# AdaLN modulation product: four weight tiles interleaved over PE column groups, with the row buffer and the row-to-column transposes laid out to match

A Trainium2 kernel in raw Bass, reviewed for correctness before it was run.

## The reference

~~~python
import math
import jax, jax.numpy as jnp
from jax import lax
import numpy as np
D_MODEL = 1024
BATCH = 1
SEQ = 128
DEPTH = 2
DEC_BATCH = 1
DEC_SEQ = 512
PAST_LEN = 128
GRID_W = 64
N_EVEN = (DEPTH + 1) // 2
N_ODD = DEPTH // 2
A_DIM = D_MODEL // 2
A_GROUPS = 4
A_GROUP_DIM = A_DIM // A_GROUPS
CHUNK = 128
B_DIM = D_MODEL // 2
B_CONV = 31
C_DIM = D_MODEL // 2
C_HEAD_DIM = 64
C_HEADS = C_DIM // C_HEAD_DIM
DECAY_LORA = 64
ICLR_LORA = 64
GATE_LORA = 128
GN_EPS = 64e-5
HEAD_DIM = 64
D_HEADS = (D_MODEL // 2) // HEAD_DIM
D_KV_HEADS = 2
D_Q_DIM = D_HEADS * HEAD_DIM
D_KV_DIM = D_KV_HEADS * HEAD_DIM
ROPE_AXIS_DIM = HEAD_DIM // 2
ROPE_THETA = 10000.0
Q_BLOCK = 128
D_FF = 2816
FFN_CONV = 3
EPS = 1e-6
kernel_name = 'hybrid_dit_gmlp_conformer_rwkv7_gqa_step'
def rmsnorm(x, g, eps=EPS):
    xf = x.astype(jnp.float32)
    y = xf * lax.rsqrt(jnp.mean(xf * xf, -1, keepdims=True) + eps)
    return (y * g.astype(jnp.float32)).astype(x.dtype)
def layernorm(x, g, b, eps=EPS):
    xf = x.astype(jnp.float32)
    xc = xf - jnp.mean(xf, -1, keepdims=True)
    y = xc * lax.rsqrt(jnp.mean(xc * xc, -1, keepdims=True) + eps)
    return (y * g.astype(jnp.float32) + b.astype(jnp.float32)).astype(x.dtype)
def adaln(x, g, shift, scale):
    return rmsnorm(x, g) * (1 + scale) + shift
def modulation(cvec, w_mod, b_mod):
    m = jax.nn.silu(cvec) @ w_mod + b_mod
    return jnp.split(m[:, None, :], 6, axis=-1)
def dwconv(x, w, b):
    k = w.shape[0]
    y = lax.conv_general_dilated(x, w[:, None, :].astype(x.dtype), window_strides=(1,),
                                 padding=[(k // 2, k // 2)],
                                 dimension_numbers=('NWC', 'WIO', 'NWC'),
                                 feature_group_count=x.shape[-1])
    return y + b.astype(x.dtype)
def token_shift_delta(x):
    xp = jnp.pad(x, ((0, 0), (1, 1), (0, 0)))
    return 0.5 * (xp[:, :-2] + xp[:, 2:]) - x
def grid_positions(n_tokens):
    rows = n_tokens // GRID_W
    row = jnp.repeat(jnp.arange(rows), GRID_W)
    col = jnp.tile(jnp.arange(GRID_W), rows)
    return row, col
def rope_axis(x, pos):
    half = x.shape[-1] // 2
    inv = ROPE_THETA ** (-jnp.arange(half, dtype=jnp.float32) / half)
    ang = pos.astype(jnp.float32)[:, None] * inv[None, :]
    cos = jnp.cos(ang)[None, :, None, :]
    sin = jnp.sin(ang)[None, :, None, :]
    x1, x2 = x[..., :half], x[..., half:]
    return jnp.concatenate([x1 * cos - x2 * sin, x1 * sin + x2 * cos], -1)
def rope2d(x):
    row, col = grid_positions(x.shape[1])
    xf = x.astype(jnp.float32)
    y = jnp.concatenate([rope_axis(xf[..., :ROPE_AXIS_DIM], row),
                         rope_axis(xf[..., ROPE_AXIS_DIM:], col)], -1)
    return y.astype(x.dtype)
def mixer_ab(h, w_in, w_out, v_g, v_b, ws, bs, conv_w, conv_b, norm_g):
    bsz, n, _ = h.shape
    z = h @ w_in
    za = jax.nn.gelu(z[..., :2 * A_DIM])
    u, v = za[..., :A_DIM], za[..., A_DIM:]
    v = layernorm(v, v_g, v_b).reshape(bsz, n // CHUNK, CHUNK, A_GROUPS, A_GROUP_DIM)
    v = jnp.einsum('gpq,bnqgc->bnpgc', ws, v) + bs.T[None, None, :, :, None]
    ya = u * v.reshape(bsz, n, A_DIM)
    zb = z[..., 2 * A_DIM:]
    glu = zb[..., :B_DIM] * jax.nn.sigmoid(zb[..., B_DIM:])
    yb = jax.nn.silu(rmsnorm(dwconv(glu, conv_w, conv_b), norm_g))
    return jnp.concatenate([ya, yb], -1) @ w_out
def wkv_scan(s0, r, w, k, v, kk, a, reverse):
    tm = lambda t: jnp.swapaxes(t, 0, 1)
    def step(s, inp):
        r_t, w_t, k_t, v_t, kk_t, a_t = inp
        sa = jnp.einsum('bhij,bhj->bhi', s, -kk_t)
        s = s * w_t[:, :, None, :] + sa[..., None] * (kk_t * a_t)[:, :, None, :] + v_t[..., None] * k_t[:, :, None, :]
        return s, jnp.einsum('bhij,bhj->bhi', s, r_t)
    s_fin, ys = lax.scan(step, s0, (tm(r), tm(w), tm(k), tm(v), tm(kk), tm(a)), reverse=reverse)
    return s_fin, tm(ys)
def rwkv_time_mix(h, r_p, k_p, v_p, s0_f, s0_b, mu_rkv, mu_wag, w0, w1, w2, a0, a1, a2,
                  g1, g2, k_k, k_a, r_k, ln_g, ln_b):
    bsz, n, _ = h.shape
    f32 = jnp.float32
    heads = lambda t: t.astype(f32).reshape(bsz, n, C_HEADS, C_HEAD_DIM)
    r = heads(r_p + token_shift_delta(r_p) * mu_rkv[0])
    k = heads(k_p + token_shift_delta(k_p) * mu_rkv[1])
    v = heads(v_p + token_shift_delta(v_p) * mu_rkv[2])
    dh = token_shift_delta(h)
    xw = h + dh * mu_wag[0]
    xa = h + dh * mu_wag[1]
    xg = h + dh * mu_wag[2]
    g = jax.nn.sigmoid(xg @ g1) @ g2
    kk = k * k_k.astype(f32).reshape(C_HEADS, C_HEAD_DIM)
    kk = kk * lax.rsqrt(jnp.sum(kk * kk, -1, keepdims=True) + 1e-12)
    k_a_h = k_a.astype(f32).reshape(C_HEADS, C_HEAD_DIM)
    def direction(d, s0, reverse):
        logw = -jax.nn.softplus(-(w0[d] + jnp.tanh(xw @ w1[d]) @ w2[d])) - 0.5
        decay = heads(jnp.exp(-jnp.exp(logw.astype(f32))))
        a = heads(jax.nn.sigmoid(a0[d] + (xa @ a1[d]) @ a2[d]))
        kd = k * (1 + (a - 1) * k_a_h)
        s_fin, y = wkv_scan(s0.astype(f32), r, decay, kd, v, kk, a, reverse)
        return y, kd, s_fin
    y_f, kd_f, s_f = direction(0, s0_f, False)
    y_b, kd_b, s_b = direction(1, s0_b, True)
    y = y_f + y_b
    yc = y - jnp.mean(y, -1, keepdims=True)
    yn = yc * lax.rsqrt(jnp.mean(yc * yc, -1, keepdims=True) + GN_EPS)
    yn = yn.reshape(bsz, n, C_DIM) * ln_g.astype(f32) + ln_b.astype(f32)
    bonus = jnp.sum(r * (kd_f + kd_b) * r_k.astype(f32), -1, keepdims=True) * v
    out = (yn + bonus.reshape(bsz, n, C_DIM)) * g.astype(f32)
    return out.astype(h.dtype), s_f, s_b
def gqa_attention(q, k, v):
    bsz, lq, nh, hd = q.shape
    grp = nh // D_KV_HEADS
    qb = (q * (hd ** -0.5)).reshape(bsz, lq // Q_BLOCK, Q_BLOCK, D_KV_HEADS, grp, hd)
    qb = jnp.moveaxis(qb, 1, 0)
    def block(qblk):
        s = jnp.einsum('bqkgd,blkd->bkgql', qblk, k, preferred_element_type=jnp.float32)
        p = jax.nn.softmax(s, axis=-1).astype(v.dtype)
        return jnp.einsum('bkgql,blkd->bqkgd', p, v)
    o = lax.map(block, qb)
    return jnp.moveaxis(o, 0, 1).reshape(bsz, lq, nh * hd)
def mixer_cd(h, w_in, w_out, s0_f, s0_b, ctx_k, ctx_v, cp, q_g, k_g, latent):
    bsz, n, _ = h.shape
    z = h @ w_in
    r_p, k_p, v_p, q, kd, vd = jnp.split(
        z, [C_DIM, 2 * C_DIM, 3 * C_DIM, 3 * C_DIM + D_Q_DIM, 3 * C_DIM + D_Q_DIM + D_KV_DIM], axis=-1)
    yc, s_f, s_b = rwkv_time_mix(h, r_p, k_p, v_p, s0_f, s0_b, *cp)
    q = rmsnorm(q.reshape(bsz, n, D_HEADS, HEAD_DIM), q_g)
    kd = rmsnorm(kd.reshape(bsz, n, D_KV_HEADS, HEAD_DIM), k_g)
    vd = vd.reshape(bsz, n, D_KV_HEADS, HEAD_DIM)
    if latent:
        q = rope2d(q)
        keys = jnp.concatenate([ctx_k.astype(kd.dtype), rope2d(kd)], axis=1)
        vals = jnp.concatenate([ctx_v.astype(vd.dtype), vd], axis=1)
    else:
        keys, vals = kd, vd
    yd = gqa_attention(q, keys, vals)
    out = jnp.concatenate([yc, yd], -1) @ w_out
    return out, kd, vd, s_f, s_b
def conv_ffn(h, w_up, cw, cb, w_down):
    z = dwconv(h @ w_up, cw, cb)
    return (jax.nn.silu(z[..., D_FF:]) * z[..., :D_FF]) @ w_down
def setup_inputs(seed: int = 0) -> dict:
    key = jax.random.key(seed)
    ks = iter(jax.random.split(key, 64))
    f32 = jnp.float32
    nrm = lambda shape, scale: jax.random.normal(next(ks), shape, f32) * scale
    lin = lambda shape: nrm(shape, shape[-2] ** -0.5)
    gain = lambda shape: 1.0 + nrm(shape, 0.02)
    uni = lambda shape: jax.random.uniform(next(ks), shape, f32)
    return {
        'x_prompt': nrm((BATCH, SEQ, D_MODEL), 1.0),
        'x_sample': nrm((DEC_BATCH, DEC_SEQ, D_MODEL), 1.0),
        'cache_k': nrm((DEC_BATCH, N_ODD, PAST_LEN, D_KV_HEADS, HEAD_DIM), 1.0),
        'cache_v': nrm((DEC_BATCH, N_ODD, PAST_LEN, D_KV_HEADS, HEAD_DIM), 1.0),
        'state_wkv_fwd': nrm((DEC_BATCH, N_ODD, C_HEADS, C_HEAD_DIM, C_HEAD_DIM), 0.5),
        'state_wkv_bwd': nrm((DEC_BATCH, N_ODD, C_HEADS, C_HEAD_DIM, C_HEAD_DIM), 0.5),
        'c': nrm((DEC_BATCH, D_MODEL), 1.0),
        'c_ctx': nrm((D_MODEL,), 1.0),
        'mod_w': lin((DEPTH, D_MODEL, 6 * D_MODEL)),
        'mod_b': nrm((DEPTH, 6 * D_MODEL), 0.02),
        'norm1_g': gain((DEPTH, D_MODEL)),
        'norm2_g': gain((DEPTH, D_MODEL)),
        'w_out': lin((DEPTH, D_MODEL, D_MODEL)),
        'ffn_up': lin((DEPTH, D_MODEL, 2 * D_FF)),
        'ffn_conv_w': nrm((DEPTH, FFN_CONV, 2 * D_FF), FFN_CONV ** -0.5),
        'ffn_conv_b': nrm((DEPTH, 2 * D_FF), 0.02),
        'ffn_down': lin((DEPTH, D_FF, D_MODEL)),
        'final_g': gain((D_MODEL,)),
        'ab_w_in': lin((N_EVEN, D_MODEL, 2 * A_DIM + 2 * B_DIM)),
        'a_vnorm_g': gain((N_EVEN, A_DIM)),
        'a_vnorm_b': nrm((N_EVEN, A_DIM), 0.02),
        'a_ws': nrm((N_EVEN, A_GROUPS, CHUNK, CHUNK), CHUNK ** -0.5),
        'a_bs': gain((N_EVEN, A_GROUPS, CHUNK)),
        'b_conv_w': nrm((N_EVEN, B_CONV, B_DIM), B_CONV ** -0.5),
        'b_conv_b': nrm((N_EVEN, B_DIM), 0.02),
        'b_norm_g': gain((N_EVEN, B_DIM)),
        'cd_w_in': lin((N_ODD, D_MODEL, 3 * C_DIM + D_Q_DIM + 2 * D_KV_DIM)),
        'c_mu_rkv': uni((N_ODD, 3, C_DIM)),
        'c_mu_wag': uni((N_ODD, 3, D_MODEL)),
        'c_w0': nrm((N_ODD, 2, C_DIM), 0.5),
        'c_w1': lin((N_ODD, 2, D_MODEL, DECAY_LORA)),
        'c_w2': lin((N_ODD, 2, DECAY_LORA, C_DIM)),
        'c_a0': nrm((N_ODD, 2, C_DIM), 0.1),
        'c_a1': lin((N_ODD, 2, D_MODEL, ICLR_LORA)),
        'c_a2': lin((N_ODD, 2, ICLR_LORA, C_DIM)),
        'c_g1': lin((N_ODD, D_MODEL, GATE_LORA)),
        'c_g2': lin((N_ODD, GATE_LORA, C_DIM)),
        'c_k_k': 0.85 + nrm((N_ODD, C_DIM), 0.02),
        'c_k_a': gain((N_ODD, C_DIM)),
        'c_r_k': nrm((N_ODD, C_HEADS, C_HEAD_DIM), 0.1),
        'c_ln_g': gain((N_ODD, C_DIM)),
        'c_ln_b': nrm((N_ODD, C_DIM), 0.02),
        'd_q_g': gain((N_ODD, HEAD_DIM)),
        'd_k_g': gain((N_ODD, HEAD_DIM)),
    }
def reference(x_prompt, x_sample, cache_k, cache_v, state_wkv_fwd, state_wkv_bwd, c, c_ctx,
              mod_w, mod_b, norm1_g, norm2_g, w_out, ffn_up, ffn_conv_w, ffn_conv_b, ffn_down, final_g,
              ab_w_in, a_vnorm_g, a_vnorm_b, a_ws, a_bs, b_conv_w, b_conv_b, b_norm_g,
              cd_w_in, c_mu_rkv, c_mu_wag, c_w0, c_w1, c_w2, c_a0, c_a1, c_a2, c_g1, c_g2,
              c_k_k, c_k_a, c_r_k, c_ln_g, c_ln_b, d_q_g, d_k_g):
    xc, xl = x_prompt, x_sample
    z0 = jnp.zeros((x_prompt.shape[0], C_HEADS, C_HEAD_DIM, C_HEAD_DIM), jnp.float32)
    new_k, new_v, new_sf, new_sb = [], [], [], []
    for layer in range(DEPTH):
        mc = modulation(c_ctx[None, :], mod_w[layer], mod_b[layer])
        ml = modulation(c, mod_w[layer], mod_b[layer])
        hc = adaln(xc, norm1_g[layer], mc[0], mc[1])
        hl = adaln(xl, norm1_g[layer], ml[0], ml[1])
        i = layer // 2
        if layer % 2 == 0:
            ab = (ab_w_in[i], w_out[layer], a_vnorm_g[i], a_vnorm_b[i], a_ws[i], a_bs[i],
                  b_conv_w[i], b_conv_b[i], b_norm_g[i])
            oc = mixer_ab(hc, *ab)
            ol = mixer_ab(hl, *ab)
        else:
            cp = (c_mu_rkv[i], c_mu_wag[i], c_w0[i], c_w1[i], c_w2[i], c_a0[i], c_a1[i], c_a2[i],
                  c_g1[i], c_g2[i], c_k_k[i], c_k_a[i], c_r_k[i], c_ln_g[i], c_ln_b[i])
            oc, kc, vc, sfc, sbc = mixer_cd(hc, cd_w_in[i], w_out[layer], z0, z0, None, None,
                                            cp, d_q_g[i], d_k_g[i], False)
            ol, _, _, _, _ = mixer_cd(hl, cd_w_in[i], w_out[layer], state_wkv_fwd[:, i], state_wkv_bwd[:, i],
                                      cache_k[:, i], cache_v[:, i], cp, d_q_g[i], d_k_g[i], True)
            new_k.append(kc)
            new_v.append(vc)
            new_sf.append(sfc.astype(x_prompt.dtype))
            new_sb.append(sbc.astype(x_prompt.dtype))
        xc = xc + mc[2] * oc
        xl = xl + ml[2] * ol
        ffn = (ffn_up[layer], ffn_conv_w[layer], ffn_conv_b[layer], ffn_down[layer])
        xc = xc + mc[5] * conv_ffn(adaln(xc, norm2_g[layer], mc[3], mc[4]), *ffn)
        xl = xl + ml[5] * conv_ffn(adaln(xl, norm2_g[layer], ml[3], ml[4]), *ffn)
    y_prompt = rmsnorm(xc, final_g)
    y_sample = rmsnorm(xl, final_g)
    return (y_prompt, y_sample, jnp.stack(new_k, axis=1), jnp.stack(new_v, axis=1),
            jnp.stack(new_sf, axis=1), jnp.stack(new_sb, axis=1))
_drawn_inputs = setup_inputs
def setup_inputs(seed=0):
    import zlib
    import numpy as np
    out = dict(_drawn_inputs(seed))
    spreads = {}
    factors = {'cache_k': 6.185,
     'cache_v': 5.403,
     'state_wkv_fwd': 8.0,
     'state_wkv_bwd': 8.0,
     'norm2_g': 3.278,
     'ffn_conv_b': 3.621,
     'final_g': 2.869,
     'a_vnorm_g': 7.013,
     'a_vnorm_b': 7.877,
     'a_bs': 7.314,
     'b_conv_b': 4.659,
     'b_norm_g': 7.761,
     'c_ln_g': 8.0,
     'c_ln_b': 8.0,
     'd_q_g': 8.0}
    for name, (base, spread) in spreads.items():
        noise = np.random.default_rng([zlib.crc32(name.encode()), seed]).standard_normal(out[name].shape)
        drawn = base * np.exp(spread * noise) if base else spread * noise
        out[name] = __import__('jax').numpy.asarray(drawn.astype(out[name].dtype))
    for name, factor in factors.items():
        out[name] = (out[name] * factor).astype(out[name].dtype)
    return out
~~~

## The kernel before

This version passed the check below.

Parts that the change does not touch are left out, as marked.

~~~python
from contextlib import ExitStack
import numpy as np
import concourse.bass as bass
from concourse import mybir
from concourse.alu_op_type import AluOpType as ALU
F32 = mybir.dt.float32
F32R = mybir.dt.float32r
ACT = mybir.ActivationFunctionType
AX = mybir.AxisListType
P = 128
D = 1024
KD = D // P
CTX, LAT = 128, 512
T = CTX + LAT
NT = T // P
HALF = T // 2
DEPTH = 2
AD = 512
KA = AD // P
TAPS = 31
PAD = TAPS // 2
GLU = PAD + CTX + PAD + LAT + PAD
CONV = GLU - 2 * PAD
FF = 2816
KF = FF // P
EPS = 1e-6
GN_EPS = 64e-5
HD = 64
HP = 4
C = 64
NC = T // C
NCC = CTX // C
HEADS = 8
FFU = 1 + CTX + 1 + LAT + 1
NARROW = KD * P
KH = KF // 2
DEEP = KH * P
SLOT = DEEP + 2 * NARROW
E_HALF = float(np.exp(-0.5))
CUTS = [(0, CTX, 0), (CTX, HALF, 1), (HALF, T, 1)]
GROUPS = [(0, CTX, 0), (CTX, T, 1)]
PAR = {}
# ... lines 43 to 52 left out
NPAR = _fields()
CONST = {"ident": 0, "ones": P, "head_ones": 2 * P, "rope_perm": 3 * P, "masks": 4 * P}
LEVELS = 6
ARENA = 37760
SCAN_STEPS = 49
SCAN_POOL = 12
# ... lines 59 to 75 left out
def build(nc, io):
    ctx = ExitStack()
    with ctx:
        def sb(name, shape, dt=F32):
            return ctx.enter_context(nc.sbuf_tensor(name, shape, dt))
        def sem(name):
            return ctx.enter_context(nc.semaphore(name))
# ... lines 83 to 86 left out
        amuls = [sb("amul%d" % layer, [P, 2, KD, 2]) for layer in range(DEPTH)]
        cvec = sb("cvec", [P, KD, 2])
        eps_c = sb("eps_c", [P, 4])
        wslot_at = -(-nc.sbuf_base // 32) * 32
# ... lines 91 to 94 left out
        ps = ctx.enter_context(nc.psum_tensor("ps", [P, 8, 512], F32))
        ident = const[:, 0:P]
        ones = const[:, P:2 * P]
        head_ones = const[:, 2 * P:3 * P]
# ... lines 99 to 133 left out
        split_pairs = {}
        tile_cols = {}
        def stream(dram, first, n, cols, split=False):
            base = sum(t[2] for t in tiles) // 2
            split_pairs[base] = sum(t[2] for t in tiles if t[4]) // 2
            tile_cols[base] = cols
            tiles.append((dram, first, n, cols, split))
            return base
        def take(pe, base, i, s):
            pe.wait_ge(w_in[s], i * 16 + 16 * (base + 1))
            pe.wait_ge(drained[s], i + base + 1)
        def have(eng, base, i, s):
            eng.wait_ge(product, i * 2 + 2 * base + s + 1)
        def tile_parts(base, s):
            return (d_hi[s], d_lo[s]) if tile_cols[base] == DEEP else (w_hi[s], w_lo[s])
        def product_of_parts(base, s, ks, k_all, hi, lo):
            wh, wl = tile_parts(base, s)
            for h in range(2):
                for kk in ks:
                    m = slice(kk * P, (kk + 1) * P)
                    t = slice(h * HALF, (h + 1) * HALF)
                    out = ps[:, 2 * s + h, 0:HALF]
                    nc.tensor.matmul(out, wh[:, m], hi[:, kk, t], start=(kk == 0), stop=False)
                    nc.tensor.matmul(out, wh[:, m], lo[:, kk, t], start=False, stop=False)
                    last = nc.tensor.matmul(out, wl[:, m], hi[:, kk, t], start=False, stop=(kk == k_all - 1))
            return last
        def take_parts(pe, base, i, s):
            pe.wait_ge(lo_ready, i * 2 + (2 * split_pairs[base] + s + 1))
            pe.wait_ge(drained[s], i + base + 1)
        def first_product(pe, base, k, hi, lo, chunk):
            take_parts(pe, base, 0, 0)
            for kk in range(k):
                chunk(kk)
                last = product_of_parts(base, 0, [kk], k, hi, lo)
            last.then_inc(product, 1)
        def project_parts_pe(pe, base, n, k, hi, lo, chunk=None):
            if chunk:
                first_product(pe, base, k, hi, lo, chunk)
                take_parts(pe, base, 0, 1)
                product_of_parts(base, 1, range(k), k, hi, lo).then_inc(product, 1)
            with pe.Fori(1 if chunk else 0, n // 2) as i:
                for s in range(2):
                    take_parts(pe, base, i, s)
                    product_of_parts(base, s, range(k), k, hi, lo).then_inc(product, 1)
        def tile_hi(act, base, i, s):
            act.wait_ge(w_in[s], i * 16 + 16 * (base + 1))
            act.wait_ge(product, i * 2 + (2 * base + s - 1))
            nc.scalar.activation(tile_parts(base, s)[0][:, :], wslot[:, s, 0:tile_cols[base]], ACT.Copy).then_inc(hi_ready, 1)
        def tile_lo(pool, base, i, s):
            wh, wl = tile_parts(base, s)
            pool.wait_ge(hi_ready, i * 2 + (2 * split_pairs[base] + s + 1))
            pool.tensor_tensor(wl[:, :], wslot[:, s, 0:tile_cols[base]], wh[:, :], ALU.subtract).then_inc(lo_ready, 1)
        def parts_act(act, base, n, use=None, then=None, st=None, per=0):
            with act.Fori(0, n // 2 - 1) as i:
                if st:
                    st.loop(i, per)
                for s in range(2):
                    tile_hi(act, base, i + 1, s)
                    if use:
                        use(i, s)
                if st:
                    st.end(n // 2 - 1)
            for s in range(2):
                if then is not None:
                    tile_hi(act, then, 0, s)
                if use:
                    use(n // 2 - 1, s)
        def parts_pool(pool, base, n, then=None, use=None):
            with pool.Fori(0, n // 2 - 1) as i:
                for s in range(2):
                    tile_lo(pool, base, i + 1, s)
                if use:
                    use(i)
            if then is not None:
                for s in range(2):
                    tile_lo(pool, then, 0, s)
            if use:
                use(n // 2 - 1)
        h = region(0, KD, T)
        sq = region(5120, KD, T)
        u = region(10240, KA, T)
        vtm = region(12800, NT, AD)
        glu = region(15360, KA, GLU)
        conv = region(18100, KA, CONV)
        ycat = region(20720, KD, T)
        wsT = region(25840, 4, P)
        vrow = region(26352, 2, AD)
        bsrow = region(27376, 4, T)
        sg = region(29936, T)
        lnst = region(30576, NT, 6)
        lnmv = region(30606, NT, 2)
        hid_hi, hid_lo = parts("hid_hi", 10240, KH, T), parts("hid_lo", 17280, KH, T)
        up = region(24320, 2, FFU)
        hid = region(27530, T)
        yv = region(25606, 2, FFU - 2)
        sil = region(26888, FFU - 2)
        h_hi, h_lo = parts("h_hi", 5120, KD, T), parts("h_lo", 31360, KD, T)
        h1_hi, h1_lo = parts("h1_hi", 21760, KD, T), parts("h1_lo", 32000, KD, T)
        y_hi, y_lo = parts("y_hi", 0, KD, T), parts("y_lo", 31360, KD, T)
        y1_hi, y1_lo = parts("y1_hi", 5120, KD, T), parts("y1_lo", 0, KD, T)
        mrow = region(31360, 48 * P)
        MOD_TILES = 24
        MOD_SLOTS = 4
        mod_ring = [region(at, MOD_SLOTS, KD * 256) for at in (10240, 0)]
        mod_in = [sem("mod_in%d" % s) for s in range(MOD_SLOTS)]
        mod_used, mod_read = sem("mod_used"), sem("mod_read")
        def modulation_first_sp(sp, layer):
            for s in range(MOD_SLOTS):
                sp.dma_start(mod_ring[layer][:, s, :], io["mod_w"][MOD_TILES * layer + s]).then_inc(mod_in[s], 16)
        def modulation_rest_sp(sp, layer):
            first = MOD_TILES * layer
            with sp.Fori(1, MOD_TILES // MOD_SLOTS) as i:
                for s in range(MOD_SLOTS):
                    sp.wait_ge(mod_used, i * MOD_SLOTS + (first + s + 1 - MOD_SLOTS))
                    sp.dma_start(mod_ring[layer][:, s, :], io["mod_w"][i * MOD_SLOTS + (first + s)]).then_inc(mod_in[s], 16)
        MOD_TURNS = MOD_TILES // MOD_SLOTS
        def modulation_tiles_pe(pe, layer, begin, end):
            first = MOD_TILES * layer
            with pe.Fori(begin, end) as i:
                for s in range(MOD_SLOTS):
                    pe.wait_ge(mod_in[s], i * 16 + (16 * first // MOD_SLOTS + 16))
                    pe.wait_ge(mod_read, i * MOD_SLOTS + (first + s + 1))
                    w = mod_ring[layer][:, s, :].rearrange("p (k m) -> p k m", k=KD)
                    for k in range(KD):
                        last = nc.tensor.matmul(ps[0:2, s, 0:256], cvec[:, k, :], w[:, k, :],
                                                start=(k == 0), stop=(k == KD - 1))
                    last.then_inc(mod_used, 1)
        def modulation_columns_pe(pe, layer):
            pe.wait_ge(mrow_ready, layer + 1)
            for j in range(48):
                last = nc.tensor.transpose(ps[:, 1, 2 * j:2 * j + 2], mrow[0:2, j * P:(j + 1) * P], ident[0:2, 0:2])
            last.then_inc(mcol_ready, 1)
        def modulation_act(act, layer, begin, end):
            first = MOD_TILES * layer
            with act.Fori(begin, end) as i:
                for s in range(MOD_SLOTS):
                    act.wait_ge(mod_used, i * MOD_SLOTS + (first + s + 1))
                    nc.scalar.activation(mrow[0:2, bass.ds(i * (256 * MOD_SLOTS) + s * 256, 256)], ps[0:2, s, 0:256],
                                         ACT.Copy).then_inc(mod_read, 1)
            if end == MOD_TURNS:
                act.drain().then_inc(mrow_ready, 1)
        def modulation_dve(dve, st, layer):
            dve.wait_ge(mcol_ready, layer + 1)
            mod, amul = mods[layer], amuls[layer]
            cols = ps[:, 1, 0:96].rearrange("p (j v) -> p j v", v=2)
            bias = par[:, PAR["mod_b"] + 48 * layer:PAR["mod_b"] + 48 * (layer + 1)]
            for v in range(2):
                st(nc.vector.tensor_tensor(mod[:, :, v], cols[:, :, v], bias, ALU.add))
            st.wait()
            for n, (name, at) in enumerate([("norm1", KD), ("norm2", 4 * KD)]):
                g = par[:, PAR[name] + KD * layer:PAR[name] + KD * (layer + 1)]
                for v in range(2):
                    st(nc.vector.scalar_tensor_tensor(out=amul[:, n, :, v], in0=mod[:, at:at + KD, v], scalar=1.0,
                                                      in1=g, op0=ALU.add, op1=ALU.mult))
        silu_ready, eps_ready = sem("silu_ready"), sem("eps_ready")
        mrow_ready, mcol_ready = sem("mrow_ready"), sem("mcol_ready")
        sq_ready, sum_ready, root_ready = sem("sq_ready"), sem("sum_ready"), sem("root_ready")
        xn_ready = sem("xn_ready")
        def warm(act, f):
            nc.scalar.activation(eps_c[:, 3:4], eps_c[:, 0:1], f)
        def squares_act(act, squares):
            for o, a in squares:
                last = nc.scalar.activation(o, a, ACT.Square)
            last.then_inc(sq_ready, 1)
        def root_act(act, turn, n, eps):
            warm(act, ACT.Sqrt)
            act.wait_ge(sum_ready, turn + 1)
            nc.scalar.activation(rs[:, :].rearrange("p (a b) -> p a b", a=2), pair(2), ACT.Sqrt, bias=eps_c[:, eps:eps + 1],
                                 scale=1.0 / (n * P)).then_inc(root_ready, 1)
        x_sq = region(36480, 2, T)
        x_squared = sem("x_squared")
        def square_of_x(act, base, i, s):
            act.wait_ge(drained[s], i + (base + 2))
            nc.scalar.activation(x_sq[:, s, :], x[:, i * 2 + s, :], ACT.Square).then_inc(x_squared, 1)
        def sum_of_x(pe, turn, i, s):
            pe.wait_ge(x_squared, i * 2 + (KD * turn + s + 1))
            for h in range(2):
                last = nc.tensor.matmul(ps[:, 4 + h, 0:HALF], ones, x_sq[:, s, h * HALF:(h + 1) * HALF],
                                        start=isinstance(i, int) and i == 0 and s == 0,
                                        stop=isinstance(i, int) and i == KD // 2 - 1 and s == 1)
            return last
        def last_product_pe(pe, base, k, hi, lo, turn, chunk):
            def tile(i, s):
                take_parts(pe, base, i, s)
                product_of_parts(base, s, range(k), k, hi, lo).then_inc(product, 1)
            first_product(pe, base, k, hi, lo, chunk)
            tile(0, 1)
            for s in range(2):
                sum_of_x(pe, turn, 0, s)
                tile(1, s)
            with pe.Fori(2, KD // 2) as i:
                for s in range(2):
                    sum_of_x(pe, turn, i - 1, s)
                    tile(i, s)
            for s in range(2):
                last = sum_of_x(pe, turn, KD // 2 - 1, s)
            last.then_inc(sum_ready, 1)
        def rms_pe(pe, turn, n):
            pe.wait_ge(sq_ready, turn + 1)
            for hh in range(2):
                for k in range(n):
                    last = nc.tensor.matmul(ps[:, 4 + hh, 0:HALF], ones, sq[:, k, hh * HALF:(hh + 1) * HALF],
                                            start=(k == 0), stop=(k == n - 1))
            last.then_inc(sum_ready, 1)
        def rms_dve(dve, st, turn):
            dve.wait_ge(root_ready, turn + 1)
            st(nc.vector.reciprocal(rs[:, :], rs[:, :]))
            st.wait()
        BY_ACT = (2, 4, 6)
        BY_POOL = 5
        BY_DVE = tuple(k for k in range(KD) if k not in BY_ACT)
        h_dve, h_act = sem("h_dve"), sem("h_act")
        def adaln_act(act, turn, n, hi):
            mod, amul = mods[turn // 2], amuls[turn // 2]
            for k in range(KD):
                if k in BY_ACT:
                    at = len(BY_ACT) * turn + BY_ACT.index(k) + 1
                    act.wait_ge(xn_ready, at)
                    for a, b, v in GROUPS:
                        last = nc.scalar.activation(h[:, k, a:b], h[:, k, a:b], ACT.Identity, scale=amul[:, n, k, v:v + 1],
                                                    bias=mod[:, 3 * KD * n + k, v:v + 1])
                    last.then_inc(h_act, 1)
                    act.wait_ge(h_act, at)
                else:
                    act.wait_ge(h_dve, len(BY_DVE) * turn + BY_DVE.index(k) + 1)
                nc.scalar.activation(hi[:, k, :], h[:, k, :], ACT.Copy).then_inc(src_hi, 1)
        def chunk_of_h(pe, turn):
            before = (KD - BY_POOL) * turn + KD * ((turn + 1) // 2)
            def chunk(kk):
                if kk < BY_POOL:
                    pe.wait_ge(src_lo["pool"], BY_POOL * turn + kk + 1)
                else:
                    pe.wait_ge(src_lo["dve"], before + kk - BY_POOL + 1)
            return chunk
        def chunk_of_ycat(pe, layer):
            before = (KD - BY_POOL) * (2 * layer + 1) + KD * layer
            return lambda kk: pe.wait_ge(src_lo["dve"], before + kk + 1)
        def source_hi(act, a, hi, ks):
            for k in ks:
                nc.scalar.activation(hi[:, k, :], a[:, k, :], ACT.Copy).then_inc(src_hi, 1)
        def source_lo(eng, who, turn, a, hi, lo, ks):
            for k in ks:
# ... lines 376 to 469 left out
        def ab_dve(dve, st):
# ... lines 471 to 500 left out
            with dve.Fori(0, TAPS - 1) as i:
                st.loop(i, KA)
                for k in range(KA):
                    st.wait(but=KA - 1)
                    st(nc.vector.scalar_tensor_tensor(
                        out=conv[:, k, :], in0=glu[:, k, bass.ds(i + 1, CONV)],
                        scalar=par[:, bass.ds(i * KA + (PAR["b_w"] + KA + k), 1)], in1=conv[:, k, :], op0=ALU.mult, op1=ALU.add))
                st.end(TAPS - 1)
            st.wait()
# ... lines 510 to 533 left out
        def yb_act(act, st, turn):
# ... lines 535 to 538 left out
            for k in range(KA):
# ... lines 540 to 542 left out
                act.wait_ge(yb_ready, k + 1)
                nc.scalar.activation(y_hi[:, KA + k, :], ycat[:, KA + k, :], ACT.Copy).then_inc(src_hi, 1)
        def yb_dve(dve, st, turn):
            source_lo(dve, "dve", KD, ycat, y_hi, y_lo, range(KA))
# ... lines 547 to 573 left out
        def ffn_act(act, st, layer):
            warm(act, ACT.Silu)
            for half in range(2):
                base, n0 = ffn[layer, half, "up"], KF * layer + KH * half
                cw, cb = PAR["conv_w"] + 6 * KF * layer + KH * half, PAR["conv_b"] + 2 * KF * layer + KH * half
                def use(i, s):
                    have(act, base, i, s)
                    act.wait_ge(hid_ready, i + (n0 + 1))
                    for a, b, v in CUTS:
                        last = nc.scalar.activation(up[:, s, 1 + a + v:1 + b + v], cut(s, a, b), ACT.Copy)
                    st(last)
                    st.wait()
                    act.sem_inc(drained[s], 1)
                    nc.scalar.activation(yv[:, s, :], up[:, s, 1:FFU - 1], ACT.Identity,
                                         scale=par[:, bass.ds(i + (cw + 2 * KF + s * KF), 1)],
                                         bias=par[:, bass.ds(i + (cb + s * KF), 1)]).then_inc(mid_ready, 1)
                    if s == 1:
                        act.wait_ge(tap_ready, i * 2 + (2 * n0 + 1))
# ... lines 592 to 596 left out
        def ffn_dve(dve, st, layer):
# ... lines 598 to 600 left out
            for half in range(2):
# ... lines 602 to 605 left out
                with dve.Fori(0, KH) as i:
                    st.loop(i, 2)
                    for s in range(2):
                        dve.wait_ge(mid_ready, i * 2 + (2 * n0 + s + 1))
                        st(nc.vector.scalar_tensor_tensor(out=yv[:, s, :], in0=up[:, s, 0:FFU - 2],
                                                          scalar=par[:, bass.ds(i + (cw + s * KF), 1)], in1=yv[:, s, :],
                                                          op0=ALU.mult, op1=ALU.add))
                        st.wait()
                        nc.vector.scalar_tensor_tensor(out=yv[:, s, :], in0=up[:, s, 2:FFU],
                                                       scalar=par[:, bass.ds(i + (cw + 4 * KF + s * KF), 1)], in1=yv[:, s, :],
                                                       op0=ALU.mult, op1=ALU.add).then_inc(tap_ready, 1)
                    st.end(KH)
# ... lines 618 to 657 left out
        U_AT = [15360 + 1280 * n for n in range(13)] + [33920, 35200]
# ... lines 659 to 703 left out
        def cd_act(act):
            def use(i, s):
                have(act, cd["in"], i, s)
                nc.scalar.activation(rkvq[:, i * 2 + s, :].rearrange("p (a b) -> p a b", a=2), pair(s),
                                     ACT.Copy).then_inc(drained[s], 1)
            parts_act(act, cd["in"], 18, use)
            qk_square_act(act, 0)
            qk_root_act(act, 0)
            for n, i, s, dst, f in ((1, 0, 0, lw, ACT.Tanh), (2, 0, 1, la, ACT.Copy), (3, 1, 0, lg, ACT.Sigmoid)):
                qk_square_act(act, n)
                qk_root_act(act, n)
# ... lines 715 to 720 left out
            nc.scalar.activation(vd.rearrange("p t m -> p (t m)"),
                                 ps[:, 4:6, :].rearrange("p a b -> p (a b)")[:, 0:T], ACT.Copy).then_inc(vd_ready, 1)
        def shift_sum(eng, st, out, a):
            n = a.shape[1]
# ... lines 725 to 750 left out
        NQ = KA + 2
# ... lines 752 to 818 left out
        UNITS = 2 * NT
        UNIT = [(e, t) for e in range(2) for t in range(NT)]
        SLOTS = 3
        USES = [("unit", n) for n in range(9)] + [("output", 0)] + [("unit", n) for n in range(9, UNITS)] + [("output", 1)]
# ... lines 823 to 825 left out
        def attn_pe(pe):
            pe.sem_inc(o_ready, 1)
            for g in range(2):
                with pe.Fori(0, 2) as j:
                    def score(n):
                        e, t = UNIT[n]
                        rows = slice(HD * e, HD * e + HD)
                        k = USES.index(("unit", n))
                        before = USES[:k - SLOTS + 1] if k >= SLOTS else []
                        units = sum(kind == "unit" for kind, _ in before)
                        pe.wait_ge(e_ready, j * UNITS + (2 * g * UNITS + units + 1))
                        if n < SLOTS or before[-1][0] == "output":
                            pe.wait_ge(o_used, j * 2 + (4 * g + len(before) - units + 1))
                        q = qs[rows, t * P:(t + 1) * P]
                        out = use_banks("unit", n)
                        if t == 0:
                            last = nc.tensor.matmul(out[:, 0:CTX], q, qk[rows, KA + g, 0:CTX], start=True, stop=True)
                        else:
                            nc.tensor.matmul(out[:, 0:LAT], q, qk[rows, KA + g, CTX:T], start=True, stop=True)
                            last = nc.tensor.matmul(out[:, LAT:T], q, ck[rows, g, :], start=True, stop=True)
                        last.then_inc(s_ready, 1)
                    def turn(n):
# ... lines 848 to 850 left out
                        for b in range(1 if t == 0 else NT):
                            last = nc.tensor.transpose(ps[:, 6 + b // 4, b % 4 * P:(b % 4 + 1) * P],
                                                       prob[:, n % SLOTS, b * P:(b + 1) * P], ident)
                        last.then_inc(pT_ready, 1)
                    def output(e):
                        rows = slice(HD * e, HD * e + HD)
                        vcols = slice(HD * g, HD * g + HD)
                        pe.wait_ge(pTs_ready, j * UNITS + (2 * g * UNITS + NT * (e + 1) + 1))
                        nc.tensor.matmul(use_banks("output", e)[rows, LAT:T], vd[:, 0, vcols], probC[:, e, :], start=True, stop=True)
                        for b in range(NT):
                            v = vd[:, 1 + b, vcols] if b < 4 else cv[:, vcols]
                            last = nc.tensor.matmul(use_banks("output", e)[rows, 0:LAT], v, probT[:, e, b, :], start=(b == 0),
                                                    stop=(b == NT - 1))
                        last.then_inc(o_ready, 1)
# ... lines 865 to 874 left out
        def attn_act(act):
# ... lines 876 to 878 left out
            for g in range(2):
                with act.Fori(0, 2) as j:
                    act.wait_ge(o_ready, j * 2 + (4 * g + 1))
                    nc.scalar.activation(qs, qk[:, j + 2 * g, :], ACT.Copy).then_inc(qs_ready, 1)
                    def expo(n):
                        e, t = UNIT[n]
# ... lines 885 to 891 left out
                    def copy(n):
                        e, t = UNIT[n]
                        act.wait_ge(pT_ready, j * UNITS + (2 * g * UNITS + n + 1))
                        if t == 0:
                            nc.scalar.activation(probC[:, e, :], ps[:, 6, 0:P], ACT.Copy).then_inc(pTs_ready, 1)
                        else:
                            q = slice((t - 1) * P, t * P)
                            nc.scalar.activation(probT[:, e, :, q], ps[:, 6:8, :].rearrange("p a (b q) -> p (a b) q", q=P)[:, 0:NT, :],
                                                 ACT.Copy).then_inc(pTs_ready, 1)
                    expo(0)
                    expo(1)
# ... lines 903 to 906 left out
        def attn_dve(dve, st):
            dve.sem_inc(o_used, 1)
            for g in range(2):
                with dve.Fori(0, 2) as j:
# ... lines 911 to 928 left out
                    def out(e):
                        rows = slice(HD * e, HD * e + HD)
                        dve.wait_ge(o_ready, j * 2 + (4 * g + e + 2))
                        nc.vector.tensor_copy(ycat1[rows, j + (KA + 2 * g), 0:CTX], use_banks("output", e)[rows, LAT:T])
                        nc.vector.tensor_copy(ycat1[rows, j + (KA + 2 * g), CTX:T],
                                              use_banks("output", e)[rows, 0:LAT]).then_inc(o_used, 1)
                    biggest(0)
                    biggest(1)
# ... lines 937 to 980 left out
        GR = [(0, 4), (4, 8), (8, NC)]
        JOBS = [("At", "act"), ("Bt", "act"), ("Kt", "act"), ("M", "dve"), ("MT", "dve"), ("NT", "dve"),
# ... lines 983 to 986 left out
        JOB_BANKS = 6
        VT_BANKS = (7, 3, 6)
        NG = len(GR)
# ... lines 990 to 995 left out
        SEQ = [[2, 0, 3, 1, 4, 5, 6, 7, 8, 9], [9, 1, 8, 0, 7, 6, 5, 4, 3, 2]]
# ... lines 997 to 1015 left out
        def ids(count):
            return ident.unsqueeze(1).to_broadcast([P, count, P])
        STRICT, INCL, LEVEL = 0, 2, 4
        def scan_bank(name, g):
# ... lines 1020 to 1041 left out
        ROUNDS = 8
        FIRST = Unit(0, 0, 0, 2)
        LAST = Unit(0, HP - 1, 1, 4 + ROUNDS * (HP - 1), prep=False)
        END = Unit(0, HP, 0, 4 + ROUNDS * (HP - 1), prep=False, tail=True)
# ... lines 1046 to 1048 left out
        def scan_pe(pe):
# ... lines 1050 to 1054 left out
            def beside(v, name):
# ... lines 1056 to 1070 left out
                if v.prep:
                    rows = slice(HD * (1 - v.d), HD * (1 - v.d) + HD)
                    if name == "QT":
                        pe.wait_ge(wa_in, v.next().i(16, 16))
                        round_of(v, "decay", stage[rows, 0:P], lw[rows])
                    if name == "X1":
                        round_of(v, "rate", stage[rows, P:2 * P], la[rows])
            def unit(v):
                d = v.d
                def job(name, *args, needs=(), xt=False):
                    for g, (a, b) in enumerate(GR):
# ... lines 1082 to 1090 left out
                        for c in range(a, b):
                            if len(args) == 1:
                                last = nc.tensor.transpose(bank[:, c - a, :], mats[args[0]][:, c, :], ident)
                            else:
                                last = nc.tensor.matmul(bank[:, c - a, :], mats[args[0]][:, c, :],
# ... lines 1096 to 1102 left out
                if d == 0:
                    pe.wait_ge(vb_ready, v.i(1, 1))
                    for g, (a, b) in enumerate(GR):
                        for c in range(a, b):
                            last = nc.tensor.transpose(ps[:, VT_BANKS[g], (c - a) * P:(c - a + 1) * P], mats["Vb"][:, c, :], ident)
                        last.then_inc(vt_made, 1)
                    pe.wait_ge(vt_read, v.i(NG, NG - 1))
# ... lines 1110 to 1175 left out
        def scan_act(act):
            def decay_and_rate(v, n, r):
                act.wait_ge(bg_made, r)
                nc.scalar.activation(halves_of((wbuf, abuf)[n]), round_banks, ACT.Tanh, scale=0.5,
                                     bias=halves[:, n, bass.ds(v.i(1, KA * v.d), 1)]).then_inc(bg_read, 1)
            def exps(v):
                act.wait_ge(scan_ready, v.u(1, 1))
# ... lines 1183 to 1193 left out
            def unit(v):
                for name, who in JOBS:
                    if who != "act":
                        continue
                    if name == "Bt" and v.d == 0:
                        for g, (a, b) in enumerate(GR):
                            act.wait_ge(vt_made, v.i(NG, g + 1))
                            nc.scalar.activation(mats["Vt"][:, a:b, :],
                                                 ps[:, VT_BANKS[g], 0:(b - a) * P].rearrange("p (c m) -> p c m", m=P),
                                                 ACT.Copy).then_inc(vt_read, 1)
                    if name == "NV":
                        if v.tail:
# ... lines 1206 to 1211 left out
                    for g, (a, b) in enumerate(GR):
                        act.wait_ge(job_ready, v.u(len(order), order[name, g][0] + 1))
                        nc.scalar.activation(mats[name][:, a:b, :], scan_bank(name, g), ACT.Copy,
                                             scale=-1.0 if name in ("AH", "UV") else 1.0).then_inc(evac["act"], 1)
            warm(act, ACT.Tanh)
# ... lines 1217 to 1228 left out
        def scan_dve(dve, st):
            def decays(v, r):
                dve.wait_ge(bg_read, r + 1)
                st(nc.vector.tensor_scalar(wbuf, wbuf, -0.5 * E_HALF, -0.5 * E_HALF, ALU.mult, ALU.add))
                st.wait()
                way = slice(None, None, 1 if v.d == 0 else -1)
                st(nc.vector.tensor_tensor_scan(gbuf[:, way], mask01[:, :], wbuf[:, way], 0.0, ALU.mult, ALU.add))
            def decays_before(v):
# ... lines 1237 to 1241 left out
            def keys_part(v):
                st.wait()
                st(nc.vector.tensor_scalar(kdbuf, abuf, 1.0, par[:, bass.ds(v.i(1, PAR["k_a"]), 1)], ALU.subtract, ALU.mult))
                st(nc.vector.tensor_tensor(abuf, kk[:, v.i(), :], abuf, ALU.mult))
            def keys_done(v):
# ... lines 1247 to 1249 left out
            def bonus_part(v):
                dve.wait_ge(kd_ready, v.u(1, 1))
                st(nc.vector.scalar_tensor_tensor(out=bacc if v.d == 0 else rkv[:, v.i(1, KA), :], in0=kdbuf,
                                                  scalar=par[:, bass.ds(v.i(1, PAR["r_k"]), 1)], in1=rkv[:, v.i(), :],
                                                  op0=ALU.mult, op1=ALU.mult))
            def bonus_sum(v):
# ... lines 1256 to 1259 left out
            def a_and_b(v):
                dve.wait_ge(exp_ready, v.u(1, 1))
                st.wait()
                for e in range(2):
                    rows = slice(HD * e, HD * e + HD)
                    nc.vector.tensor_tensor(mats["A"][rows, :, rows], per_chunk(kk[rows, v.i(), :]), per_chunk(wbuf[rows]),
                                            ALU.mult).then_inc(mult_dve, 1)
                    nc.vector.tensor_tensor(mats["B"][rows, :, rows], per_chunk(abuf[rows]), per_chunk(e2buf[rows]),
                                            ALU.mult).then_inc(mult_dve, 1)
            def tail_bonus(v):
# ... lines 1270 to 1292 left out
            def tail_affine(v):
                p = v.last_pair()
                y = ycat1[:, p.i(), :]
                st.wait()
                st(nc.vector.tensor_scalar(y, y, par[:, bass.ds(p.i(1, PAR["ln_g"]), 1)],
                                           par[:, bass.ds(p.i(1, PAR["ln_b"]), 1)], ALU.mult, ALU.add))
            def tail_add(v):
                p = v.last_pair()
# ... lines 1301 to 1351 left out
            def unit(v):
                d = v.d
                st(nc.vector.tensor_copy(gend, gbuf[:, (C - 1 if d == 0 else 0):T:C]))
                for e in range(2):
                    rows = slice(HD * e, HD * e + HD)
                    nc.vector.tensor_tensor(mats["R"][rows, :, rows], per_chunk(rkv[rows, v.i(), :]), per_chunk(gbuf[rows]),
                                            ALU.mult).then_inc(r_ready, 1)
                beside(v, "head")
# ... lines 1360 to 1404 left out
                for e in range(2):
                    rows = slice(HD * e, HD * e + HD)
                    y = per_chunk(ycat1[rows, v.i(), :])
                    y_banks = ps[rows, 4:7, :].rearrange("p a (c m) -> p (a c) m", m=P)[:, 0:NC, rows]
                    if d == 0:
                        nc.vector.tensor_copy(y, y_banks).then_inc(y_read, 1)
# ... lines 1411 to 1433 left out
        def scan_pool(pool, st):
            def hold():
                pool.sem_inc(pool_passed, 1)
            def k_matrix(v):
                pool.wait_ge(kd_ready, v.u(1, 1))
                pool.wait_ge(exp_ready, v.u(1, 1))
                for e in range(2):
                    rows = slice(HD * e, HD * e + HD)
                    st(pool.tensor_tensor(mats["K"][rows, :, rows], per_chunk(kdbuf[rows]), per_chunk(e2buf[rows]), ALU.mult))
                    st.wait()
                pool.sem_inc(mult_pool, 1)
            def v_matrix(v):
                for e in range(2):
                    rows = slice(HD * e, HD * e + HD)
                    st(pool.tensor_copy(mats["Vb"][rows, :, rows], per_chunk(rkv[rows, v.i(1, 2 * KA), :])))
                    st.wait()
                    hold()
# ... lines 1451 to 1499 left out
        LOADS = 5
# ... lines 1501 to 1506 left out
        EARLY = 1
# ... lines 1508 to 1514 left out
        def _(sp):
            for name, dst in (("cvec", cvec[:, :, :]), ("const", const[:, :])):
                sp.dma_start(dst, io[name]).then_inc(start_in, 16)
            modulation_first_sp(sp, 0)
# ... lines 1519 to 1577 left out
        def _(act):
            st = Steps(act, act_step)
            act.wait_ge(start_in, 32)
            nc.scalar.activation(cvec[:, :, :], cvec[:, :, :], ACT.Silu).then_inc(silu_ready, 1)
            act.wait_ge(eps_ready, 3)
            act.sem_inc(mod_read, MOD_SLOTS)
            modulation_act(act, 0, 0, EARLY)
            act.wait_ge(loaded, 16 * LOADS)
# ... lines 1586 to 1717 left out
def constants():
# ... lines 1719 to 1728 left out
    for m in masks():
        c[:, at:at + C] = np.tile(m, (2, 1))
# ... lines 1731 to 1750 left out
def kernel(**inputs):
# ... lines 1752 to 1756 left out
    aps = {n: nc.dram_tensor("in_" + n, v.shape, mybir.dt.from_np(v.dtype), kind="ExternalInput").ap() for n, v in io.items()}
    for n, shape in OUTS.items():
        aps[n] = nc.dram_tensor("out_" + n, shape, F32, kind="ExternalOutput").ap()
# ... lines 1760 to 1762 left out
def layout(a):
    io = {}
    io["x_fm"] = np.ascontiguousarray(np.concatenate([a["x_prompt"][0], a["x_sample"][0]], 0).T.reshape(KD, P, T).transpose(1, 0, 2))
    io["cvec"] = np.ascontiguousarray(np.stack([a["c_ctx"], a["c"][0]], 1).reshape(KD, P, 2).transpose(1, 0, 2))
    fields = {
        "norm1": a["norm1_g"], "norm2": a["norm2_g"], "final": a["final_g"], "mod_b": a["mod_b"],
# ... lines 1769 to 1775 left out
        "qk_g": np.concatenate([np.tile(a["d_q_g"][0], 2 * KA), np.tile(a["d_k_g"][0], 4)]),
# ... lines 1777 to 1794 left out
    io["bs_rows"] = np.ascontiguousarray(np.broadcast_to(np.tile(a["a_bs"][0], (1, NT))[None], (P, 4, T)))
# ... lines 1796 to 1815 left out
OUTS = {"y": (P, KD, T), "new_k": (HD, 2, CTX), "new_v": (CTX, P), "new_state": (2 * HP, P, P)}
NCONST = 4 * P + (4 + 2 * LEVELS) * C
# ... lines 1818 to 1826 left out
~~~

## The change

The modulation product multiplies a two-column conditioning vector by 24 weight tiles per layer, so each matmul fills only two columns of the PE array. The change gives each of the four ring slots its own 32-column group, and issues the four slots' matmuls side by side for each `k` so that they can overlap. The evacuated rows stay on their slot's partitions, which shrinks `mrow` from 6144 to 1536 columns. The transposes then pick rows and an identity block at the same partitions.

~~~diff
--- before.py
+++ after.py
@@ -230,11 +230,11 @@
         h_hi, h_lo = parts("h_hi", 5120, KD, T), parts("h_lo", 31360, KD, T)
         h1_hi, h1_lo = parts("h1_hi", 21760, KD, T), parts("h1_lo", 32000, KD, T)
         y_hi, y_lo = parts("y_hi", 0, KD, T), parts("y_lo", 31360, KD, T)
         y1_hi, y1_lo = parts("y1_hi", 5120, KD, T), parts("y1_lo", 0, KD, T)
-        mrow = region(31360, 48 * P)
         MOD_TILES = 24
         MOD_SLOTS = 4
+        mrow = region(31360, MOD_TILES // MOD_SLOTS * 256)
         mod_ring = [region(at, MOD_SLOTS, KD * 256) for at in (10240, 0)]
         mod_in = [sem("mod_in%d" % s) for s in range(MOD_SLOTS)]
         mod_used, mod_read = sem("mod_used"), sem("mod_read")
         def modulation_first_sp(sp, layer):
@@ -249,28 +249,33 @@
         MOD_TURNS = MOD_TILES // MOD_SLOTS
         def modulation_tiles_pe(pe, layer, begin, end):
             first = MOD_TILES * layer
             with pe.Fori(begin, end) as i:
+                w = [mod_ring[layer][:, s, :].rearrange("p (k m) -> p k m", k=KD) for s in range(MOD_SLOTS)]
                 for s in range(MOD_SLOTS):
                     pe.wait_ge(mod_in[s], i * 16 + (16 * first // MOD_SLOTS + 16))
                     pe.wait_ge(mod_read, i * MOD_SLOTS + (first + s + 1))
-                    w = mod_ring[layer][:, s, :].rearrange("p (k m) -> p k m", k=KD)
-                    for k in range(KD):
-                        last = nc.tensor.matmul(ps[0:2, s, 0:256], cvec[:, k, :], w[:, k, :],
+                for k in range(KD):
+                    for s in range(MOD_SLOTS):
+                        last = nc.tensor.matmul(ps[32 * s:32 * s + 2, s, 0:256], cvec[:, k, :], w[s][:, k, :],
                                                 start=(k == 0), stop=(k == KD - 1))
-                    last.then_inc(mod_used, 1)
+                        if k == KD - 1:
+                            last.then_inc(mod_used, 1)
         def modulation_columns_pe(pe, layer):
             pe.wait_ge(mrow_ready, layer + 1)
             for j in range(48):
-                last = nc.tensor.transpose(ps[:, 1, 2 * j:2 * j + 2], mrow[0:2, j * P:(j + 1) * P], ident[0:2, 0:2])
+                n = j // 2
+                rows = slice(32 * (n % MOD_SLOTS), 32 * (n % MOD_SLOTS) + 2)
+                at = n // MOD_SLOTS * 256 + j % 2 * P
+                last = nc.tensor.transpose(ps[:, 1, 2 * j:2 * j + 2], mrow[rows, at:at + P], ident[rows, rows])
             last.then_inc(mcol_ready, 1)
         def modulation_act(act, layer, begin, end):
             first = MOD_TILES * layer
             with act.Fori(begin, end) as i:
                 for s in range(MOD_SLOTS):
                     act.wait_ge(mod_used, i * MOD_SLOTS + (first + s + 1))
-                    nc.scalar.activation(mrow[0:2, bass.ds(i * (256 * MOD_SLOTS) + s * 256, 256)], ps[0:2, s, 0:256],
-                                         ACT.Copy).then_inc(mod_read, 1)
+                    rows = slice(32 * s, 32 * s + 2)
+                    nc.scalar.activation(mrow[rows, bass.ds(i * 256, 256)], ps[rows, s, 0:256], ACT.Copy).then_inc(mod_read, 1)
             if end == MOD_TURNS:
                 act.drain().then_inc(mrow_ready, 1)
         def modulation_dve(dve, st, layer):
             dve.wait_ge(mcol_ready, layer + 1)
~~~

## The check

The check is the build for the chip, then a run in the instruction-level simulator with its race detector on. The run must end, and the outputs must be finite and agree with the reference within bounds. The ways it can end:

A. it passes
B. a data race: two accesses to the same memory (SBUF, PSUM or DRAM) that nothing orders, a PSUM bank conflict among them
C. a semaphore race: a wait that different increments can meet, or an increment or clear that is not ordered with a wait and can change what the wait sees
D. deadlock or hang: instructions wait on each other for ever, whether the build finds the cycle, the simulator stops, or the run times out
E. NaN or inf turns up in an output or on the way
F. wrong values: finite, but they differ from the reference by more than the check allows
G. a read of memory that was never written or still holds another tile's data, or an access out of bounds
H. the build refuses the kernel: no space, an operand or instruction that the hardware rules do not allow, or a check of the builder such as low-precision accumulation
I. the chip stops the program with an error

## The review, before the run

**Tile mapping.** Turn `i`, slot `s` holds tile 4i+s. ACT writes it to `mrow[32s:32s+2, 256i:256i+256]`. The transpose for column `j` uses n = j//2, rows 32(n%4) and `at = n // MOD_SLOTS * 256 + j % 2 * P`. For j=47, n=23, the rows are 96:98 and `at` is 1280+128, ending at 1536, the new width. Every element read has been written. `ident[rows, rows]` is the 2×2 diagonal block on the same partitions as the data, so the values stay correct.

**PSUM accumulation.** The four groups are now open together, but group `s` lies in bank `s` and quadrant `s`. The Trainium skill (PSUM) says a starting matmul clears bits over its own bank and the quadrants it writes. No group clears another's bits. `start=(k == 0)` and `stop=(k == KD - 1)` still hold per group.

**`mod_read`.** It starts at 4. PE at turn i, slot s needs 4i+first+s+1, which is the ACT read of slot s in turn i-1. For layer 1, 4+24=28 meets the first four thresholds, 25 to 28. All waits now come before any matmul of the turn, so each matmul has at least its former waits. No weight matmul touches banks 1 to 3 with less ordering than before.

**`mod_used`.** There are still four increments per turn, in slot order, on the `k == KD - 1` matmuls. ACT waits for 4i+first+s+1, so slot s is finished. PE may still be writing bank s+1, which is a different bank from the one ACT reads.

**Ring and deadlock.** SP refills slot s at turn i after `mod_used` reaches 4(i-1)+first+s+1. PE needs all four loads of one turn, and those depend only on the previous turn's finished matmuls. ACT's reads of turn i-1 do not depend on PE's turn i. There is no cycle, and the split at `EARLY` does not alter the mapping.

**`mrow` reuse.** The new span is 31360 to 32896, inside the old 31360 to 37504. The first write still starts at 31360. The known neighbours there, `h_lo`, `y_lo` and `h1_lo`, fill all 128 partitions, so moving from partitions 0:2 to the four quadrants exposes no new pair among them. `act.drain().then_inc(mrow_ready, 1)` still orders every ACT write before the first transpose. That also orders ACT's reads of bank 1 before the transposes write it.

**Operand rules.** Starts of 0, 32, 64 and 96 with two partitions suit ACT, whose input and output partitions match. For the PE, the Trainium skill (TensorE) allows 0/32/64/96 as tile positions. The visible kernel already uses starts 0 and 64. Starts 32 and 96 are new, both as an output column (`ps[32 * s:32 * s + 2, ...]`) and as an operand row (`mrow[rows, ...]`). A builder that derives positions only for 0/32/64 would refuse s=3.

**Least trusted place.** This is `modulation_columns_pe`. Its 48 transposes now come from four row tiles and all write bank 1 with no wait between them. The pair j=1 (rows 0:2) and j=2 (rows 32:34) is the first switch. The Trainium skill (PSUM) warns that different row tiles must not write one bank and quadrant at the same time. The destinations are disjoint columns and program order is fixed. A detector working on addresses and engine order stays silent, while one that models concurrent row tiles would report a bank conflict. On silicon this deserves separate banks per row tile, or a wait at each switch.

**Numerics.** The operands and the order of `k` within each group are unchanged, so no drift is expected.

The arithmetic, counts and lifetimes close. What remains is whether the build accepts start 96 and whether the simulator models row-tile bank conflicts.

A: 62%
B: 15%
C: 1%
D: 2%
E: 1%
F: 3%
G: 2%
H: 13%
I: 1%

Forecast: A

## The result

The version failed with a data race.

~~~text
PsumBankConflict: PSUM bank conflict (core 0): PE WRITE(ps) and the earlier PE WRITE(ps) both use PSUM bank 1, partitions 0-31, and nothing orders them: the earlier instruction is PE instruction #210 and engine PE is only synchronized with PE instructions through #208. PSUM collision: two Tensor Engine matmuls from different row tiles (stationary operands at SBUF partitions 0 and 32, tiling mode 32x128) write the same PSUM bank quadrant (partitions 0-127 and 0-127) without ordering. The PE array runs different row tiles of one tiling mode concurrently; on trn2 this is NRT error 1004 (PSUM_COLLISION) at 4 or more fp32 columns per matmul and silently wrong sums at 1-2 columns. Order the two with a semaphore wait, or put them on different banks. (neuron-cc's scheduler fences such pairs, in a pass concourse does not run; Tile serializes the accesses to each PSUM bank.)
Prior Instruction I-728 :  PE Matmult out=[dt.float32@ps_set+514:[[4096, 128], [1, 2]]] in=[dt.float32@const_set:[[1536, 2], [1, 2]], dt.float32@arena_set+31488:[[37760, 2], [1, 128]]] start_tensor_calc=True stop_tensor_calc=True is_transpose=True tile_size=(32, 128) tile_position=(0, 0) 
Current Instruction I-729 :  PE Matmult out=[dt.float32@ps_set+516:[[4096, 128], [1, 2]]] in=[dt.float32@const_set+49184:[[1536, 2], [1, 2]], dt.float32@arena_set+1239680:[[37760, 2], [1, 128]]] start_tensor_calc=True stop_tensor_calc=True is_transpose=True tile_size=(32, 128) tile_position=(32, 0) 
~~~

## The repair

A later version passed the same check. Against the failing version:

~~~diff
--- before.py
+++ after.py
@@ -260,36 +260,41 @@
                                                 start=(k == 0), stop=(k == KD - 1))
                         if k == KD - 1:
                             last.then_inc(mod_used, 1)
         def modulation_columns_pe(pe, layer):
             pe.wait_ge(mrow_ready, layer + 1)
             for j in range(48):
                 n = j // 2
                 rows = slice(32 * (n % MOD_SLOTS), 32 * (n % MOD_SLOTS) + 2)
                 at = n // MOD_SLOTS * 256 + j % 2 * P
-                last = nc.tensor.transpose(ps[:, 1, 2 * j:2 * j + 2], mrow[rows, at:at + P], ident[rows, rows])
+                to = 4 * (n // MOD_SLOTS) + 2 * (j % 2)
+                last = nc.tensor.transpose(ps[:, n % MOD_SLOTS, to:to + 2], mrow[rows, at:at + P], ident[rows, rows])
             last.then_inc(mcol_ready, 1)
         def modulation_act(act, layer, begin, end):
             first = MOD_TILES * layer
             with act.Fori(begin, end) as i:
                 for s in range(MOD_SLOTS):
                     act.wait_ge(mod_used, i * MOD_SLOTS + (first + s + 1))
                     rows = slice(32 * s, 32 * s + 2)
                     nc.scalar.activation(mrow[rows, bass.ds(i * 256, 256)], ps[rows, s, 0:256], ACT.Copy).then_inc(mod_read, 1)
             if end == MOD_TURNS:
                 act.drain().then_inc(mrow_ready, 1)
         def modulation_dve(dve, st, layer):
             dve.wait_ge(mcol_ready, layer + 1)
             mod, amul = mods[layer], amuls[layer]
-            cols = ps[:, 1, 0:96].rearrange("p (j v) -> p j v", v=2)
             bias = par[:, PAR["mod_b"] + 48 * layer:PAR["mod_b"] + 48 * (layer + 1)]
-            for v in range(2):
-                st(nc.vector.tensor_tensor(mod[:, :, v], cols[:, :, v], bias, ALU.add))
+            turns = MOD_TILES // MOD_SLOTS
+            for s in range(MOD_SLOTS):
+                cols = ps[:, s, 0:4 * turns].rearrange("p (i h v) -> p i h v", h=2, v=2)
+                to = mod.rearrange("p (i s h) v -> p i s h v", s=MOD_SLOTS, h=2)
+                of = bias.rearrange("p (i s h) -> p i s h", s=MOD_SLOTS, h=2)
+                for v in range(2):
+                    st(nc.vector.tensor_tensor(to[:, :, s, :, v], cols[:, :, :, v], of[:, :, s, :], ALU.add))
             st.wait()
             for n, (name, at) in enumerate([("norm1", KD), ("norm2", 4 * KD)]):
                 g = par[:, PAR[name] + KD * layer:PAR[name] + KD * (layer + 1)]
                 for v in range(2):
                     st(nc.vector.scalar_tensor_tensor(out=amul[:, n, :, v], in0=mod[:, at:at + KD, v], scalar=1.0,
                                                       in1=g, op0=ALU.add, op1=ALU.mult))
         silu_ready, eps_ready = sem("silu_ready"), sem("eps_ready")
         mrow_ready, mcol_ready = sem("mrow_ready"), sem("mcol_ready")
         sq_ready, sum_ready, root_ready = sem("sq_ready"), sem("sum_ready"), sem("root_ready")
~~~

## Which parts matter

Each of these was run through the same check:

- only the part of the repair at lines 269 to 269 (from `last = nc.tensor.transpose(ps[:, 1, 2 * j:2 * j + 2], mrow[rows, at:at`) of the failing version: read memory that it had not written, or went out of bounds ("RuntimeError: Attempt to read data for psum tensor ps (id: 1) accessed memory that's partially uninitialized")
- only the part of the repair at lines 283 to 286 (from `cols = ps[:, 1, 0:96].rearrange("p (j v) -> p j v", v=2)`) of the failing version: failed with a data race, as before

## Why

**Where it fails.** The fault is in `modulation_columns_pe`. The failing version takes each transpose's input from `rows = slice(32 * (n % MOD_SLOTS), 32 * (n % MOD_SLOTS) + 2)`, but still writes every result to bank 1: `last = nc.tensor.transpose(ps[:, 1, 2 * j:2 * j + 2], mrow[rows, at:at + P], ident[rows, rows])`. Before the change all 48 inputs were `mrow[0:2, ...]`, so all 48 came from one row tile. Now they come from four, and the row tile changes after every second `j`.

**The pair the tool names.** The printed operands identify it.

- The earlier instruction reads `arena_set+31488`. That is 31360 + 128, so partition 0 and `at` = 128, which is j=1. It writes `ps_set+514`, which is 512 + 2: bank 1, column 2.
- The later one reads `arena_set+1239680`. That is 32·37760 + 31360, so partition 32 and `at` = 0, which is j=2 (n=1). It writes `ps_set+516`: bank 1, column 4. Its identity block is at 49184 = 32·1536 + 32, row 32 and column 32.

The transposes contract over two partitions, and the tool prints `tile_size=(32, 128)` with positions (0, 0) and (32, 0). The PE runs different row tiles of one tiling mode concurrently. Both instructions write all 128 partitions of bank 1, and no semaphore wait stands between them. Disjoint columns do not separate them, because the rule goes by bank and quadrant. Program order does not either: the tool counts PE as synchronized only through #208, while the earlier write is #210.

The new weight matmuls do not have this fault. Each contracts over all 128 partitions of `cvec`, so there is no second row tile, and each slot has its own bank.

**The cure.** The repair writes `ps[:, n % MOD_SLOTS, to:to + 2]` with `to = 4 * (n // MOD_SLOTS) + 2 * (j % 2)`. The bank index is now the row-tile index, so no two row tiles of these transposes share a bank. Transposes that share a bank share a row tile. Each bank receives 6 turns × 4 = 24 columns. The row tiles may still overlap in time, but no longer in one bank; this does not merely quiet the checker.

**The VectorE lines.** The new loop in `modulation_dve` follows the moved results and does not touch the race. It reads `ps[:, s, 0:4 * turns]` as (i, h, v) and adds into `mod` viewed as (i, s, h). Since j = 2(4i + s) + h, the order of `mod` is unchanged.

**What the part runs decide.** The VectorE part alone failed with the data race, as before. The transpose line alone ended in a read of partially uninitialized `ps`, not in the bank conflict. The old `ps[:, 1, 0:96]` fits: bank 1 then holds transposed columns only in 0:24, and beyond that, of the writes printed here, only the matmul rows at partitions 32:34. So the transpose line removes the conflict and the VectorE lines are its necessary companion.

**Not settled.** A semaphore wait at each row-tile switch, which the tool offers as another remedy, was not run. The message does not name the layer, and the addresses are the same for both; but #210 is below the 2 × 192 weight matmuls that precede layer 1's transposes, so if the number counts executed instructions the pair is layer 0's.

## On a chip

Yes, very likely: the tool message says different row tiles run concurrently on trn2 and that such pairs give error 1004 at 4 or more fp32 columns per matmul and silently wrong sums at 1-2 columns. These transposes write two columns each, so wrong modulation values without an error are the likely form. This rests on the tool message and on the row-tile rule that the review cites from the PSUM page; no chip run is shown, and those figures are given for matmuls, not for transposes in particular.

## The review in hindsight

The review found the place, the rule and the very pair, j=1 and j=2, and called it the least trusted. It then forecast A with 62% and gave B 15%.

The step that went wrong is the weight put on "The destinations are disjoint columns and program order is fixed. A detector working on addresses and engine order stays silent". Neither half answers the rule it had just cited, which speaks of one bank and quadrant, not of addresses. In-order issue also does not stop row tiles from overlapping. The review left open whether the checker models row tiles but weighed the silent kind higher, although the check's own list names a PSUM bank conflict under B.

The closing lines kept the suspicion, as "whether the simulator models row-tile bank conflicts", but the forecast went to A although no line of code had closed it. Every transpose names bank 1, `rows` changes with `n`, and the loop has no wait. That was enough to forecast B before any run.

The 13% for H leaned on start 96, which the review itself had just found allowed as a tile position. The repaired version keeps that start and passed.

## What to carry to other kernels

When operands of small matmuls or transposes move to other partitions, check the outputs again: instructions from different row tiles can run concurrently on the PE. Check whether two row tiles of one tiling mode write one PSUM bank and quadrant with no wait or explicit drain between them. Disjoint columns and program order do not count there, because the rule goes by bank and quadrant and different row tiles of one tiling mode can overlap. When results move to other banks, move the reader's indices in the same edit, or it can read memory that was never written.
